# A change to a kernel

A Trainium2 kernel in Tile. Each change is traced through the code before it is run; then its result is given, and at the end why.

## The inputs

From the reference program:

~~~python
D_MODEL = 1024
BATCH = 1
SEQ = 512
DEPTH = 1
CHUNK = 64
Q_BLOCK = 128
PLE_DIM = 256
D_FF = 4 * D_MODEL
EPS = 1e-6
GLA_HEADS = 4
GLA_DK = D_MODEL // 16
GLA_DV = D_MODEL // 8
GLA_GATE_RANK = 16
GLA_TAU = 16.0
GLA_WIDTH = GLA_HEADS * GLA_DV
MLA_HEADS = 8
MLA_NOPE = 64
MLA_ROPE = 32
MLA_V = 64
MLA_QK = MLA_NOPE + MLA_ROPE
MLA_Q_RANK = 256
MLA_KV_RANK = 128
MLA_WIDTH = MLA_HEADS * MLA_V
ROPE_THETA = 10000.0
D_MIX = GLA_WIDTH + MLA_WIDTH
IN_SPLITS = (GLA_HEADS * GLA_DK, GLA_HEADS * GLA_DK, GLA_WIDTH, GLA_GATE_RANK,
             GLA_WIDTH, MLA_Q_RANK, MLA_KV_RANK, MLA_ROPE)
D_IN = (GLA_HEADS * GLA_DK * 2 + GLA_WIDTH * 2 + GLA_GATE_RANK
        + MLA_Q_RANK + MLA_KV_RANK + MLA_ROPE)
DEPTH_2 = 2
N_MIXERS = 2
POOL_WINDOWS = (2, 4, 8, 16)
POOL_GROUPS = len(POOL_WINDOWS)
POOL_GW = D_MODEL // POOL_GROUPS
N_HEADS = 16
HEAD_DIM = D_MODEL // N_HEADS
LEFT_CHUNKS = 8
BAND_CHUNKS = LEFT_CHUNKS + 1
BAND = BAND_CHUNKS * CHUNK
REL_CLIP = 256
def setup_inputs(seed=0):
    out = dict(first_inputs(seed))
    for name, value in second_inputs(seed + 1).items():
        if name != "x":
            out[name + "_2"] = value
    return out
def setup_inputs(seed=0):
    import zlib
    import numpy as np
    out = dict(_drawn_inputs(seed))
    spreads = {}
    factors = {'gla_gate_b': 2.862,
     'mla_q_norm': 5.756,
     'mla_kv_norm': 3.155,
     'qk_norm_q': 5.426,
     'qk_norm_k': 5.377,
     'ple_norm': 4.417,
     'b_ple_gate': 4.48,
     'mix_norm_2': 5.76,
     'ffn_norm_2': 4.712,
     'pool_b_2': 4.63,
     'attn_q_norm_2': 8.0,
     'attn_k_norm_2': 8.0,
     'attn_rel_bias_2': 8.0,
     'ffn_conv_b_2': 6.759}
    for name, (base, spread) in spreads.items():
        noise = np.random.default_rng([zlib.crc32(name.encode()), seed]).standard_normal(out[name].shape)
        drawn = base * np.exp(spread * noise) if base else spread * noise
        out[name] = __import__('jax').numpy.asarray(drawn.astype(out[name].dtype))
    for name, factor in factors.items():
        out[name] = (out[name] * factor).astype(out[name].dtype)
    return out
~~~

## The kernel

This version passes the check below. Parts that the changes do not touch are left out, as marked.

~~~python
from contextlib import ExitStack
import numpy as np
import concourse.bass as bass
import concourse.tile as tile
from concourse import mybir
from concourse._compat import with_exitstack
F32 = mybir.dt.float32
F32R = mybir.dt.float32r
I32 = mybir.dt.int32
AF = mybir.ActivationFunctionType
OP = mybir.AluOpType
AX = mybir.AxisListType
P = 128
T = 512
NT = T // P
DM = 1024
KD = DM // P
FF1 = 4096
FF2 = 2816
EPS = 1e-6
NEG = -1e30
LEVELS = (64, 32, 16, 8, 4, 2, 1)
WINDOWS = (2, 4, 8, 16)
PW = 144
TWO_PI = 6.283185307179586
RC1 = 6.28125
RC2 = 0.00193500518798828125
RC3 = TWO_PI - RC1 - RC2
MAGIC = 12582912.0
def groups(n):
    k = -(-n // 8)
    size = [n // k + (i < n % k) for i in range(k)]
    at, out = 0, []
    for s in size:
        out.append(list(range(at, at + s)))
        at += s
    return out
G1 = groups(FF1 // P)
G2 = groups(FF2 // P)
COLS = {}
ncol = 0
for _name, _n in (
    ("attn_norm", 8), ("mlp_norm", 8), ("ple_norm", 8), ("b_ple", 8), ("mix0", 8), ("mix1", 8), ("ffn0", 8),
    ("ffn1", 8), ("pool_b", 8), ("pool_s", 8), ("q_norm", 2), ("kv_norm", 1), ("mla_gq", 1), ("mla_gk", 1),
    ("att_gq", 1), ("att_gk", 1), ("cw0", 66), ("cw1", 66), ("cb0", 22), ("cb1", 22),
):
    COLS[_name] = ncol
    ncol += _n
class Pace:
    def __init__(self):
        self.free = dict.fromkeys(("tensor", "vector", "scalar", "gpsimd", "sync"), 0.0)
        self.ready, self.open, self.banks, self.table = {}, {}, [0.0] * 8, None
        self.mine, self.step = set(), 0
    def allot(self, tile):
        self.ready[tile.tensor.name] = self.banks.pop(0)
        self.open[tile.tensor.name] = (0, 0.0)
    def give_up(self, n):
        for name in sorted(self.open, key=lambda k: self.open[k][0])[-n:]:
            self.banks.append(self.open.pop(name)[1])
    @staticmethod
    def size(x):
        return int(np.prod(x.shape[1:]))
    def note(self, engine, op, args, kw):
        aps = [x for x in list(args) + list(kw.values()) if hasattr(x, "tensor") and hasattr(x, "free_size")]
        outs = aps[:1] + ([kw["accum_out"]] if kw.get("accum_out") is not None else [])
        ins = aps[1:] + (aps[:1] if op == "copy_predicated" else [])
        n, m = self.size(outs[0]), max([self.size(x) for x in ins], default=0)
        if engine == "tensor":
# ... lines 69 to 72 left out
            else:
                cost = max(0.214, n / 600) * (0.5 if outs[0].shape[0] == 64 else 1)
        elif engine == "vector":
            fast = op in ("tensor_copy", "tensor_scalar") and all(x.space == "SB" or "SB" in str(x.space) for x in aps)
            cost = 0.068 + (m if op == "tensor_reduce" else n) / (1920 if fast else 960)
            if any(n > 1 and x.free_size() == 1 for x in ins):
                cost += 0.063
        elif engine == "scalar":
            cost = 0.09 + n / 1190 + (0.093 if len(outs) > 1 or hasattr(kw.get("scale"), "tensor") else 0)
        elif engine == "gpsimd":
            cost = 0.23 + 0.165 * n if kw.get("op") == OP.pow else 0.1 + n / (350 if ins else 1400)
        else:
            cost = outs[0].shape[0] * n * 4 / 360e3
        if engine == "scalar":
            f = next((str(x) for x in args if isinstance(x, mybir.ActivationFunctionType)), "")
            if any(f.endswith(x) for x in ("Exp", "Ln", "Sin", "Silu", "Sigmoid")) and f != self.table:
                self.table = f
                cost += 1.28
        needs = ins + [x for x in outs if x.tensor.name not in self.mine or engine != "tensor"]
        start = max([self.free[engine]] + [self.ready.get(x.tensor.name, 0.0) for x in needs])
        if engine == "tensor":
# ... lines 94 to 103 left out
    def __init__(self, pace, name, real):
        self.pace, self.name, self.real = pace, name, real
    def __getattr__(self, op):
        call = getattr(self.real, op)
        def issue(*args, **kw):
            self.pace.note(self.name, op, args, kw)
            return call(*args, **kw)
        return issue
class Engines:
    def __init__(self, pace, nc):
        for name in pace.free:
            setattr(self, name, Engine(pace, name, getattr(nc, name)))
class Norm:
    def __init__(self, gain):
        self.gain, self.xs, self.acc, self.count = gain, [None] * KD, None, 0
        self.ms = self.r = self.R = None
    def has(self, k):
        return lambda: self.xs[k] is not None
    def has_r(self):
        return self.r is not None
    def has_row(self):
        return self.R is not None
class Block:
    NS, N3, NSM = 64, 8, 48
    NW, NL = 4, 3
    AHEAD_M, AHEAD_A = (1, 1), (3, 2)
    SLACK = 0.1
    ROOM = 5
    PM, PG = 2, 3
    DEC, SCT = 1, 2
    HELP = 0.0
    def __init__(self, ctx, tc, a):
        self.pace = Pace()
        self.tc, self.nc, self.a = tc, Engines(self.pace, tc.nc), a
        self.sp = ctx.enter_context(tc.tile_pool(name="sp", bufs=1))
        self.pp = ctx.enter_context(tc.tile_pool(name="pp", bufs=1, space=bass.MemoryType.PSUM))
        ctx.enter_context(tc.manual_schedule())
        self.tasks, self.issued = [], 0
        self.units, self.loaded, self.ready_units = [], {}, {}
        self.n_load = self.n_split = self.n_use = self.n_free = 0
        self.banks = 0
        self.done = set()
    def spawn(self, gen, prio):
        self.issued += 1
        self.tasks.append([(prio, self.issued), gen, None])
        self.step(self.tasks[-1])
    def step(self, task):
        try:
            task[2] = next(task[1])
        except StopIteration:
            self.tasks = [u for u in self.tasks if u is not task]
    def drive(self):
        ready = self.pace.ready
        while self.tasks:
            for t in sorted(self.tasks, key=lambda t: t[0]):
                while callable(t[2]) and t[2]() and t in self.tasks:
                    self.step(t)
            able = [(max([ready.get(x.tensor.name, 0.0) for x in t[2]], default=0.0), t) for t in self.tasks
                    if not callable(t[2])]
            if not able:
                if any(callable(t[2]) and t[2]() for t in self.tasks):
                    continue
                assert not self.tasks, "tasks wait for each other"
                return
            now = self.pace.free["tensor"] + self.SLACK
            best = min([(t[0], t) for at, t in able if at <= now], default=None, key=lambda e: e[0])
            self.step(best[1] if best else min(able, key=lambda e: (e[0], e[1][0]))[1])
    def has(self, what):
        return lambda: what in self.done
    def room(self, most=None):
        most = self.ROOM if most is None else most
        return lambda: self.banks <= most
    def slot(self, name, dt=F32, shape=(P, T)):
        return self.sp.tile(list(shape), dt, tag="s2", bufs=self.NS, name=name)
    def slot3(self, name, dt=F32, shape=(P, 768)):
        return self.sp.tile(list(shape), dt, tag="s3", bufs=self.N3, name=name)
    def small(self, name, n, dt=F32):
        return self.sp.tile([P, 16], dt, tag="sm", bufs=self.NSM, name=name)[:, :n]
    def bank(self, name):
        self.banks += 1
        assert self.banks <= 8
        t = self.pp.tile([P, T], F32, tag="ps", bufs=8, name=name)
        self.pace.allot(t)
        return t
    def free(self, n=1):
        self.banks -= n
        self.pace.give_up(n)
    def col(self, name, i=0, rows=slice(0, P)):
        c = COLS[name] + i
        return self.cols[rows, c:c + 1]
    def load_units(self, most=None):
        while self.n_load < min(self.n_split + self.NL, len(self.units)) and (most is None or self.n_load < most):
            src, cols = self.units[self.n_load]
            t = self.sp.tile([P, 1024], F32, tag="ws", bufs=self.NL, name="ws")
            self.nc.sync.dma_start(t[:, :cols], src)
            self.loaded[self.n_load] = t
            self.n_load += 1
    def split_unit(self):
        self.load_units()
        nc, n = self.nc, self.n_split
        cols = self.units[n][1]
        t = self.loaded.pop(n)
        h = self.sp.tile([P, 1024], F32R, tag="wh", bufs=self.NW, name="wh")
        l = self.sp.tile([P, 1024], F32R, tag="wl", bufs=self.NW, name="wl")
# ... lines 208 to 211 left out
        for cs in (slice(0, cols // 2), slice(cols // 2, cols)):
            nc.scalar.activation(h[:, cs], t[:, cs], AF.Copy)
            self.sub(l[:, cs], t[:, cs], h[:, cs].bitcast(F32))
        self.ready_units[n] = h, l
        self.load_units()
    def splitter(self):
        while self.n_split < len(self.units):
            yield lambda: self.n_split - self.n_free < self.NW
            self.load_units()
            yield [self.loaded[self.n_split]] + ([self.freed_by[self.n_split - self.NW]] if self.n_split >= self.NW else [])
            self.split_unit()
    def unit(self, *shape):
        n = self.n_use
        self.n_use += 1
        yield lambda: n in self.ready_units
        cols = self.units[n][1]
        assert cols == shape[0] * shape[1], (cols, shape)
        self.got = tuple(t[:, :cols].rearrange("p (k n) -> p k n", k=shape[0]) for t in self.ready_units.pop(n))
    def used(self, ps):
        self.freed_by.append(ps)
        self.freed.append(self.pace.ready[ps.tensor.name])
        self.n_free += 1
    def sub(self, out, a, b):
        p = self.pace
        n = p.size(out)
        at = max(p.ready.get(x.tensor.name, 0.0) for x in (out, a, b))
        late = [max(p.free[e], at) + n * c for e, c in (("vector", 1 / 960), ("gpsimd", 1 / 420))]
        (self.nc.gpsimd if late[1] + self.HELP < late[0] else self.nc.vector).tensor_sub(out, a, b)
    def mm3(self, out, a, b, start, stop):
        mm = self.nc.tensor.matmul
        mm(out, a[0], b[0], start=start, stop=False, skip_group_check=True)
        mm(out, a[0], b[1], start=False, stop=False, skip_group_check=True)
        mm(out, a[1], b[0], start=False, stop=stop, skip_group_check=True)
    def hilo(self, name, src, scale=None, rows=P, cols=T):
        nc = self.nc
        h, l = self.slot(name + "h", F32R), self.slot(name + "l", F32R)
        hh, ll = h[:rows, :cols], l[:rows, :cols]
        if scale is None:
            nc.scalar.activation(hh, src, AF.Copy)
            nc.vector.tensor_sub(ll, src, hh.bitcast(F32))
        else:
            nc.scalar.activation(hh, src, AF.Copy, scale=scale)
            nc.vector.scalar_tensor_tensor(ll, src, scale, hh.bitcast(F32), op0=OP.mult, op1=OP.subtract)
        return h, l
    def power(self, name, src, n):
        out = self.small(name, n)
        self.nc.gpsimd.tensor_tensor(out, src, self.mhalf[:, :n], op=OP.pow)
        return out
    def fm(self, ps, unit, acts, at=0, n=None):
        n = n or unit[0].shape[1]
        for k in range(n):
            yield lambda: acts[k] is not None
            yield [*unit, *acts[k]]
            self.mm3(ps, (unit[0][:, at + k], unit[1][:, at + k]), acts[k], k == 0, k == n - 1)
    def tm(self, xs, out):
        for u in range(2):
            yield from self.unit(4, 256)
            unit = self.got
            for k in range(4):
                yield lambda: xs[4 * u + k] is not None
                x = xs[4 * u + k]
                for j in range(NT):
                    if j % 2 == 0:
                        yield [*unit, *x]
                    self.mm3(out[j // 2][:, (j % 2) * 256:(j % 2 + 1) * 256],
                             (x[0][:, j * P:(j + 1) * P], x[1][:, j * P:(j + 1) * P]), (unit[0][:, k], unit[1][:, k]),
                             u + k == 0 and j % 2 == 0, u == 1 and k == 3)
            self.used(out[1])
    def prep(self, norm, d, x, row=True):
        yield [x]
        norm.xs[d] = self.hilo("xs", x, scale=self.col(norm.gain, d))
        self.square(norm, x, row)
    def square(self, norm, x, row=True, late=True):
        nc = self.nc
        sq = self.slot("sq")
        nc.scalar.activation(sq, x, AF.Square)
        if norm.acc is None:
            norm.acc = sq
        else:
            (nc.vector if late and norm.count > 5 else nc.gpsimd).tensor_add(norm.acc, norm.acc, sq)
        norm.count += 1
        if norm.count == KD:
            self.spawn(self.stats(norm, row), 1)
    def stats(self, norm, row):
# ... lines 296 to 298 left out
        ps = self.bank("pst")
# ... lines 300 to 302 left out
        norm.acc = None
        norm.ms = self.small("ms", NT)
        nc.vector.tensor_scalar(norm.ms, ps[:, :NT], 1.0 / DM, EPS, op0=OP.mult, op1=OP.add)
        self.free()
        norm.r = self.power("r", norm.ms, NT)
        if not row:
            return
        yield [norm.r]
        dg = self.slot("dg")
        for j in range(NT):
            nc.vector.tensor_scalar(dg[:, j * P:(j + 1) * P], self.ident, norm.r[:, j:j + 1], None, op0=OP.mult)
        yield self.room(7)
        yield [dg]
        ps = self.bank("psr")
        nc.tensor.matmul(ps, self.ones, dg, start=True, stop=True)
        R = self.slot("R")
        nc.scalar.activation(R, ps, AF.Copy)
        self.free()
        norm.R = R
    def add_to(self, m, ps, after):
        yield [ps]
        self.nc.vector.tensor_add(self.x[m], self.x[m], ps)
        self.free()
        after(m)
    def units_mix(self):
        a = self.a
        u = [(a["w_ckv"][0], 1024), (a["w_cq"][0], 1024), (a["w_cq"][1], 1024), (a["w_misc"][0], 512)]
        u += [(a["w_gqk"][i], 1024) for i in range(4)]
        u += [(a["w_gv"][i], 1024) for i in range(4)] + [(a["w_gr"][i], 1024) for i in range(4)]
        u += [(a["w_out"][i], 1024) for i in range(8)]
        return u
    def mix_start(self, norm):
        nc, a = self.nc, self.a
        xin = []
        def load(d):
            t = self.slot("xin")
            nc.sync.dma_start(t, a["xT"][d])
            xin.append(t)
        def split(d):
            norm.xs[d] = self.hilo("xs", xin[d], scale=self.col(norm.gain, d))
        load(0)
        load(1)
        self.load_units(1)
        for d in range(2, KD):
            load(d)
        self.load_units(2)
        nc.sync.dma_start(self.ident, a["c_ident"])
        self.load_units(3)
        split(0)
        split(1)
        self.split_unit()
        for d in range(2, KD):
            split(d)
        self.split_unit()
        for d in range(KD):
            self.square(norm, xin[d], late=False)
        self.split_unit()
        self.wu_in = []
        for src, n in [(a["w_ukv"][0][:, i * 512:(i + 1) * 512], 512) for i in range(2)] + [
                (a["w_uq"][g][:, k * 384:(k + 1) * 384], 384) for g in range(2) for k in range(2)]:
            t = self.slot("wu")
            nc.sync.dma_start(t[:, :n], src)
            self.wu_in.append((t, n))
        self.gla_m = [self.slot(f"gm{i}", F32R) for i in range(3)]
        tmp = []
        for i, n in enumerate((512, 384, 256)):
            t = self.slot("gmf")
            nc.sync.dma_start(t[:, :n], a["c_decay"][:, 512 * i:512 * i + n] if i < 2 else a["c_decay"][:, 896:1152])
            tmp.append((i, n, t))
        self.mask = self.slot("mask", I32)
        nc.sync.dma_start(self.mask[:, :448], a["c_mask"])
        self.rows = self.slot("rows")
        nc.sync.dma_start(self.rows[:, :192], a["g_rows"].partition_broadcast(P))
        self.w2 = self.rows[:, 192:448]
        nc.sync.dma_start(self.w2[32:49], a["gate_w2"])
        pi, inv = self.small("pi", NT, I32), self.small("inv", 16)
        nc.sync.dma_start(pi, a["pos"])
        nc.sync.dma_start(inv, a["c_freq"].partition_broadcast(P))
        def later():
            yield lambda: norm.count == KD
            yield [t for _, _, t in tmp] + [self.rows, pi, inv]
            for i, n, t in tmp:
                nc.vector.tensor_copy(self.gla_m[i][:, :n], t[:, :n])
            self.gkc = self.small("gkc", 1)
            nc.vector.tensor_mul(self.gkc[:96], self.col("mla_gq", rows=slice(0, 96)),
                                 self.col("mla_gk", rows=slice(0, 96)))
            yield from self.rope_tables(pi, inv)
        return later()
    def rope_tables(self, pi, inv):
        nc, v = self.nc, self.nc.vector
        pf = self.small("pf", NT)
        v.tensor_copy(pf, pi)
# ... lines 395 to 409 left out
        self.rope = {}
        for i, key in enumerate("qk"):
            t = self.slot("rope" + key)
            for m, src in enumerate((c, s)):
                dst = t[:, m * 128:(m + 1) * 128].rearrange("p (j h i) -> p j h i", j=NT, h=2)
                g = self.rows[:, 128 + 32 * i:160 + 32 * i].rearrange("p (h i) -> p h i", h=2)
# ... lines 416 to 420 left out
    def latent(self, i, ps, norm):
        nc, v, s = self.nc, self.nc.vector, self.nc.scalar
        yield [ps]
        if i < 3:
# ... lines 425 to 427 left out
        else:
            t = self.slot("misc")
            s.activation(t[:48], ps[:48], AF.Copy)
            yield norm.has_row
            yield [t, norm.R]
# ... lines 433 to 437 left out
    def lat_stats(self, norm):
        nc, v = self.nc, self.nc.vector
        ps = self.bank("pls")
        for g, tiles in enumerate((self.lat[:1], self.lat[1:])):
            for j in range(NT):
                for i, t in enumerate(tiles):
                    nc.tensor.matmul(ps[:, g * NT + j:g * NT + j + 1], t[2][:, j * P:(j + 1) * P], self.ones[:, :1],
                                     start=i == 0, stop=i == len(tiles) - 1, skip_group_check=True)
        ex = self.small("ex", NT)
        v.tensor_scalar(ex, norm.ms, EPS, None, op0=OP.mult)
# ... lines 448 to 456 left out
    def mla_weights(self):
        out = []
        for t, n in self.wu_in:
            yield [t]
            h, l = self.hilo("wu", t[:, :n], cols=n)
            out.append((h[:, :n], l[:, :n]))
        self.wu, self.wu_in = out, None
    def rotate(self, out, src, tab, j, n):
        v = self.nc.vector
        C, S = (t[:, j] if j is not None else t for t in tab)
# ... lines 467 to 469 left out
        if j is not None:
            C = C[:, None, :].to_broadcast([P, n, 32])
            S = S[:, None, :].to_broadcast([P, n, 32])
# ... lines 473 to 480 left out
        yield [t[2] for t in self.lat]
# ... lines 482 to 484 left out
        ps = self.bank("pkr")
# ... lines 486 to 646 left out
        def finish():
            yield lambda: count[1] == NT
            yield [ob]
            self.att[pr] = self.hilo("om", ob)
            self.free()
# ... lines 652 to 659 left out
        def finish(i, ps):
            yield norm.has_row
            yield [ps, norm.R]
            t = self.slot("gqk")
            if i < 2:
                v.scalar_tensor_tensor(t, ps, 0.125, norm.R, op0=OP.mult, op1=OP.mult)
            else:
                v.tensor_mul(t, ps, norm.R)
            self.free()
            (self.gq if i < 2 else self.gk)[i % 2] = t
# ... lines 670 to 698 left out
    def gla(self):
# ... lines 700 to 823 left out
        def finish(j, po):
            js = slice(j * P, (j + 1) * P)
            yield self.has("g")
            yield [po]
            sq = self.slot("osq")
            s.activation(sq, po, AF.Square)
            yield [sq]
            ss = self.small("oss", 4)
            v.tensor_reduce(ss, sq.rearrange("p (h i) -> p h i", h=4), axis=AX.X, op=OP.add)
            v.tensor_scalar(ss, ss, 1.0 / 128, EPS, op0=OP.mult, op1=OP.add)
            ro = self.power("ro", ss, 4)
            yield [ro]
            on = self.slot("on")
            for hd in range(4):
                hs = slice(hd * P, (hd + 1) * P)
                v.scalar_tensor_tensor(on[:, hs], po[:, hs], ro[:, hd:hd + 1], self.gg[j][:, hs], op0=OP.mult, op1=OP.mult)
            yield self.room(7)
            yield [on]
            if self.og is None:
                self.og = [(self.slot("ogh", F32R), self.slot("ogl", F32R)) for h in range(4)]
            ps = self.bank("pot")
            for hd in range(4):
                nc.tensor.transpose(ps[:, hd * P:(hd + 1) * P], on[:, hd * P:(hd + 1) * P], self.ident)
            for hd in range(4):
                s.activation(self.og[hd][0][:, js], ps[:, hd * P:(hd + 1) * P], AF.Copy)
            for hd in range(4):
                v.tensor_sub(self.og[hd][1][:, js], ps[:, hd * P:(hd + 1) * P], self.og[hd][0][:, js].bitcast(F32))
            self.free()
            out.append(j)
            if len(out) == NT:
                self.done.add("gla")
        self.og = None
# ... lines 856 to 859 left out
        for j in range(NT):
            yield lambda: j in sct
            got = dec.pop(j)
            if j + 1 < NT:
# ... lines 864 to 868 left out
                kd = self.slot("kd")
                s.activation(kd[:, :256], ps[:, :256], AF.Copy)
                self.free()
            yield self.room(7)
            yield [sct[j]] + ([state] if j else [])
            po = self.bank("po")
            for hd in range(4):
                hs = slice(hd * P, (hd + 1) * P)
                nc.tensor.matmul(po[:, hs], sct[j][:, hs], self.vg[j][:, hs], start=hd == 0, stop=False, skip_group_check=True)
                if j and hd % 2:
                    fs = slice((hd - 1) * P, (hd + 1) * P)
                    nc.tensor.matmul(po[:, fs], got[hd // 2][2][:, :P], state[:, fs], start=False, stop=True,
                                     skip_group_check=True)
            del sct[j]
            ou = self.slot("ou")
            s.activation(ou, po, AF.Copy)
            self.free()
            self.spawn(finish(j, ou), self.PG)
            if j + 1 < NT:
# ... lines 888 to 905 left out
                state = new
    def part_out(self, acts, after=lambda m: None):
        n = len(acts)
        for u in range(n):
            yield from self.unit(8, 128)
            unit = self.got
            for i in range(8 // n):
                yield self.room()
                ps = self.bank("pw")
                yield from self.fm(ps, unit, acts, i * n, n)
                if i == 8 // n - 1:
                    self.used(ps)
                self.spawn(self.add_to(8 // n * u + i, ps, after), 0)
    def load_x(self, name):
        tiles = [self.slot(name) for d in range(KD)]
        for d in range(KD):
            self.nc.sync.dma_start(tiles[d], self.a["xT"][d])
        return tiles
    def mix(self, norm, after):
        self.att = [None] * 4
        self.lat, self.kr_raw, self.gl, self.wu = [None] * 3, None, None, None
        self.gq, self.gk = [None] * 2, [None] * 2
        later = self.mix_start(norm)
        self.spawn(self.splitter(), 0)
        self.spawn(later, 4)
        self.spawn(self.mla_weights(), 5)
        self.spawn(self.mla(norm), self.PM)
        self.spawn(self.gla(), self.PG)
        for i in range(4):
            n = 128 if i < 3 else 64
            yield from self.unit(8, n)
            unit = self.got
            yield self.room()
            ps = self.bank("pl")
            yield from self.fm(ps if i < 3 else ps[:64], unit, norm.xs)
            self.used(ps)
            self.spawn(self.latent(i, ps, norm), 0)
        yield from self.gla_inputs(norm)
        yield norm.has_r
        yield from self.gla_values(norm)
        norm.xs = unit = None
        self.x = self.load_x("x")
        yield lambda: None not in self.att[:2]
        yield from self.part_out(self.att[:2])
        yield self.has("gla")
        yield from self.part_out(self.og)
        yield lambda: None not in self.att
        yield from self.part_out(self.att[2:], after)
        self.att = self.og = self.gg = self.vg = self.gq = self.gk = None
    def units_mlp(self):
        a = self.a
        ups = [[(a["w_up"][i], 1024) for i in g] for g in G1]
        downs = [[(a["w_down"][gi * 8 + m], len(g) * 128) for m in range(KD)] for gi, g in enumerate(G1)]
        return self.weave(ups, downs)
    @staticmethod
    def weave(ups, downs):
        out = list(ups[0])
        for i in range(1, len(ups)):
            out += ups[i] + downs[i - 1]
        return out + downs[-1]
    def down(self, acts, after):
        for m in range(KD):
            yield from self.unit(len(acts), 128)
            unit = self.got
            yield self.room()
            ps = self.bank("pdn")
            yield from self.fm(ps, unit, acts)
            self.used(ps)
            self.spawn(self.add_to(m, ps, after), 0)
    def product(self, norm, name, finish):
        yield from self.unit(8, 128)
        unit = self.got
        yield self.room()
        ps = self.bank(name)
        yield from self.fm(ps, unit, norm.xs)
        self.used(ps)
        self.spawn(finish(ps), 0)
    def mlp(self, norm, after):
        v, s = self.nc.vector, self.nc.scalar
        def finish(acts, i, ps):
            yield norm.has_row
            yield [ps, norm.R]
            t = self.slot3("ht")[:, :T]
            v.scalar_tensor_tensor(t, ps, 0.0, norm.R, op0=OP.max, op1=OP.mult)
            self.free()
            yield [t]
            s.activation(t, t, AF.Square)
            acts[i] = self.hilo("h", t)
        pend = None
        for gi, g in enumerate(G1):
            acts = [None] * len(g)
            for i in range(len(g)):
                yield from self.product(norm, "pup", lambda ps, acts=acts, i=i: finish(acts, i, ps))
            if gi == len(G1) - 1:
                norm.xs = None
                self.spawn(self.load_p(), 5)
            if pend is not None:
                yield from self.down(pend, lambda m: None)
            pend = acts
        yield from self.down(pend, after)
    def units_ple(self):
        a = self.a
        u = [(a["w_proj"][0], 1024), (a["w_proj"][1], 1024)]
        return u + [(a["w_gate1"][i], 1024) for i in range(8)]
    def load_p(self):
        self.ph = [None] * 2
        for d in range(2):
            t = self.slot("pin")
            self.nc.sync.dma_start(t, self.a["pT"][d])
            yield [t]
            self.ph[d] = self.hilo("ph", t)
    def ple(self, norm, after):
        v, s = self.nc.vector, self.nc.scalar
        proj = [None] * KD
        def keep(m, ps):
            yield [ps]
            proj[m] = self.slot("proj")
            s.activation(proj[m], ps, AF.Copy)
            self.free()
        for u in range(2):
            yield from self.unit(8, 128)
            unit = self.got
            for m in range(4):
                yield self.room()
                ps = self.bank("ppj")
                yield from self.fm(ps, unit, self.ph, 2 * m, 2)
                if m == 3:
                    self.used(ps)
                self.spawn(keep(4 * u + m, ps), 0)
        self.ph = None
        def finish(m, ps):
            yield norm.has_row
            yield [ps, norm.R]
            t = self.slot3("gt")[:, :T]
            v.tensor_mul(t, ps, norm.R)
            self.free()
            yield [t]
            s.activation(t, t, AF.Sigmoid, bias=self.col("b_ple", m))
            yield [t]
            v.tensor_mul(t, t, proj[m])
            v.tensor_add(self.x[m], self.x[m], t)
            proj[m] = None
            after(m)
        for m in range(KD):
            yield from self.product(norm, "pgt", lambda ps, m=m: finish(m, ps))
        norm.xs = None
    def units_pool(self):
        return [(self.a["w_pool"][i], 1024) for i in range(2)]
    def pool(self, norm, after):
        nc, v, s = self.nc, self.nc.vector, self.nc.scalar
        pm = []
        for i in range(3):
            t = self.slot("pm")
            pm.append(t)
            nc.sync.dma_start(t[:, :3 * PW], self.a["c_pool"][i])
        def pmat(g, first):
            c = 2 * g + (1 if first else 0)
            return pm[c // 3][:, (c % 3) * PW:(c % 3 + 1) * PW]
# ... lines 1064 to 1068 left out
        def keep(g, b, ps):
            yield [ps]
            for c in range(2):
                s.activation(us[2 * b + c][g // 2][:, (g % 2) * 256:(g % 2 + 1) * 256], ps[:, c * 256:(c + 1) * 256], AF.Copy)
            self.free()
            kept[0] += 1
# ... lines 1075 to 1092 left out
        norm.xs = None
        yield lambda: kept[0] == 8 and norm.has_r()
        yield [norm.r]
        for i in range(2):
            for j in range(NT):
                v.tensor_scalar(us[j][i], us[j][i], norm.r[:, j:j + 1], None, op0=OP.mult)
        def finish(m, ps):
            yield [ps]
            t = self.slot3("pt")[:, :T]
            s.activation(t, ps, AF.Identity, scale=self.col("pool_s", m), bias=sb[:, m:m + 1])
            self.free()
            yield [t]
            v.tensor_add(self.x[m], self.x[m], t)
            after(m)
        for m in range(KD):
            yield self.room()
            yield [us[j][m // 4] for j in range(NT)] + pm
# ... lines 1110 to 1115 left out
    def units_ffn(self, L):
        a = self.a
        ups = [sum(([(a[f"w_fg{L}"][i], 1024), (a[f"w_fv{L}"][i], 1024)] for i in g), []) for g in G2]
        downs = [[(a[f"w_fo{L}_{gi}"][m], len(g) * 128) for m in range(KD)] for gi, g in enumerate(G2)]
        return self.weave(ups, downs)
    def ffn(self, L, norm, after):
        v, s = self.nc.vector, self.nc.scalar
        cw = [lambda i, t=t: self.col(f"cw{L}", t * 22 + i) for t in range(3)]
        def gate(i, ps, got):
# ... lines 1125 to 1137 left out
        def value(ps, got, acts, i):
            yield norm.has_row
            yield [ps, norm.R]
            t = self.slot("fv")
            v.tensor_mul(t, ps, norm.R)
            self.free()
            yield lambda: got
            yield [t, *got]
            v.tensor_mul(t, t, got[0])
            acts[i] = self.hilo("y", t)
        pend = None
        for gi, g in enumerate(G2):
            acts = [None] * len(g)
            for n, i in enumerate(g):
                got = []
                yield from self.product(norm, "pf", lambda ps, i=i, got=got: gate(i, ps, got))
                yield from self.product(norm, "pf", lambda ps, n=n, got=got, acts=acts: value(ps, got, acts, n))
            if gi == len(G2) - 1:
                norm.xs = None
            if pend is not None:
                yield from self.down(pend, lambda m: None)
            pend = acts
        yield from self.down(pend, after)
    def units_att(self):
        a = self.a
        u = []
        for g in range(4):
            for w in ("w_v", "w_q", "w_k"):
                u += [(a[w][2 * g + i], 1024) for i in range(2)]
        return u + [(a["w_o"][i], 1024) for i in range(8)]
    def attention(self, norm, after):
        nc, v, s = self.nc, self.nc.vector, self.nc.scalar
        self.att, self.qk, self.va, self.heads, self.free_heads = [None] * 8, {}, {}, {}, 2
        gc = self.small("agc", 1)
        v.scalar_tensor_tensor(gc, self.col("att_gq"), 8.0, self.col("att_gk"), op0=OP.mult, op1=OP.mult)
        ex = []
        def heads():
            for pr in range(8):
                g = pr // 2
                yield lambda: all((g, w, b) in self.qk for w in range(2) for b in range(2)) and self.free_heads > 0
                self.free_heads -= 1
                tiles = []
# ... lines 1180 to 1189 left out
        def norms(g, w, b, ps):
# ... lines 1191 to 1193 left out
            if w == 0:
                s.activation(t, ps, AF.Copy)
                self.free()
            yield lambda: ex
# ... lines 1198 to 1209 left out
        def keep(g, b, ps):
            yield norm.has_r
            if not ex:
                ex.append(self.small("aex", NT))
                v.tensor_scalar(ex[0], norm.ms, 64.0 * EPS, None, op0=OP.mult)
            yield [ps, norm.r]
            t = self.slot("aqkv")
            for c in range(2):
                cs = slice(c * 256, (c + 1) * 256)
                s.activation(t[:, cs], ps[:, cs], AF.Copy, scale=norm.r[:, 2 * b + c:2 * b + c + 1])
            self.free()
            self.va[g, b] = t
        def pairs():
            def load(pr):
                tiles = []
                for h in range(2):
                    tiles.append(self.slot("bias"))
                    nc.sync.dma_start(tiles[h], self.a["rel"][2 * pr + h])
                return tiles
            ahead = load(0)
            for pr in range(8):
                bias, ahead = ahead, load(pr + 1) if pr < 7 else None
                yield bias
                for e in bias:
                    nc.gpsimd.memset(e[:64, T - 64:], NEG)
                yield lambda: pr in self.heads and (pr // 2, 0) in self.va and (pr // 2, 1) in self.va
                yield from self.attend(
                    pr, lambda k, h, pr=pr: self.va[pr // 2, k // 2][:, (k % 2) * 256 + (pr % 2 * 2 + h) * 64:][:, :64],
                    lambda t, pr=pr: self.qk[pr // 2, 0, t // 2][1][:, (t % 2) * 4 + pr % 2 * 2:][:, :2], bias, "a", *self.AHEAD_A)
        self.spawn(heads(), 2)
        self.spawn(pairs(), 2)
        for g in range(4):
            for w in (2, 0, 1):
                yield self.room(self.ROOM - 1)
                pss = [self.bank("paq") for b in range(2)]
                yield from self.tm(norm.xs, pss)
                for b in range(2):
                    self.spawn(keep(g, b, pss[b]) if w == 2 else norms(g, w, b, pss[b]), 0)
        norm.xs = None
        yield lambda: None not in self.att[:4]
        yield from self.part_out(self.att[:4])
        yield lambda: None not in self.att[:6]
        yield from self.part_out(self.att[4:6])
        yield lambda: None not in self.att
        yield from self.part_out(self.att[6:], after)
        self.att = self.va = self.qk = None
    STAGES = ("mix", "mlp", "ple", "pool", "ffn0", "att", "ffn1")
    GAIN = dict(mix="attn_norm", mlp="mlp_norm", ple="ple_norm", pool="mix0", ffn0="ffn0", att="mix1", ffn1="ffn1")
    def everything(self, stages):
        nc, a = self.nc, self.a
        units = dict(mix=self.units_mix, mlp=self.units_mlp, ple=self.units_ple, pool=self.units_pool,
                     ffn0=lambda: self.units_ffn(0), att=self.units_att, ffn1=lambda: self.units_ffn(1))
        for st in stages:
            self.units += units[st]()
        self.freed, self.freed_by = [], []
        self.cols = self.sp.tile([P, ncol], F32, tag="cols", name="cols")
        nc.sync.dma_start(self.cols, a["cols"])
        self.ident = self.sp.tile([P, P], F32, tag="ident", name="ident")
        self.ones = self.sp.tile([P, P], F32, tag="ones", name="ones")
        nc.vector.memset(self.ones, 1.0)
        self.halves = self.sp.tile([P, 2], F32, tag="halves", name="halves")
        nc.vector.memset(self.halves, 0.0)
        for c in range(2):
            nc.vector.memset(self.halves[c * 64:(c + 1) * 64, c:c + 1], 1.0)
        self.mhalf = self.sp.tile([P, 8], F32, tag="mhalf", name="mhalf")
        nc.vector.memset(self.mhalf, -0.5)
        warm = self.small("warm", 1)
        nc.scalar.activation(warm, self.ones[:, :1], AF.Copy)
        self.spawn(self.main(stages), 9)
        self.drive()
    def main(self, stages):
        run = dict(mix=self.mix, mlp=self.mlp, ple=self.ple, pool=self.pool, att=self.attention,
                   ffn0=lambda *x: self.ffn(0, *x), ffn1=lambda *x: self.ffn(1, *x))
        rows = dict(pool=False, att=False)
        norm = Norm(self.GAIN[stages[0]])
        if stages[0] != "mix":
            self.nc.sync.dma_start(self.ident, self.a["c_ident"])
            self.x = self.load_x("x")
            self.spawn(self.splitter(), 0)
            for d in range(KD):
                self.spawn(self.prep(norm, d, self.x[d], rows.get(stages[0], True)), 0)
            if stages[0] == "ple":
                self.spawn(self.load_p(), 0)
        for i, st in enumerate(stages):
            if i + 1 < len(stages):
                nxt = Norm(self.GAIN[stages[i + 1]])
                row = rows.get(stages[i + 1], True)
                def after(m, nxt=nxt, row=row):
                    self.spawn(self.prep(nxt, m, self.x[m], row), 0)
            else:
                nxt = None
                def after(m):
                    self.nc.sync.dma_start(self.a["out"][m], self.x[m])
            yield from run[st](norm, after)
            norm = nxt
@with_exitstack
def block_kernel(ctx: ExitStack, tc: tile.TileContext, arrays, stages=Block.STAGES):
    Block(ctx, tc, arrays).everything(stages)
def pack_fm(w, kts):
    k, m = w.shape
    t = w.reshape(k // P, P, m // P, P)[kts]
    return np.ascontiguousarray(t.transpose(2, 1, 0, 3)).reshape(m // P, P, len(kts) * P)
def pack_tm(w, n=512, ks=2):
    k, m = w.shape
    t = w.reshape(k // (ks * P), ks, P, m // n, n)
    return np.ascontiguousarray(t.transpose(3, 0, 2, 1, 4)).reshape(-1, P, ks * n)
def pack_parts(w, parts):
    out = []
    for kts in parts:
        t, n = pack_fm(w, kts), 8 // len(kts)
        out.append(t.reshape(-1, n, P, len(kts) * P).transpose(0, 2, 1, 3).reshape(-1, P, 8 * P))
    return np.ascontiguousarray(np.concatenate(out))
def decay_matrix():
    j, i = np.arange(P)[:, None], np.arange(P)[None, :]
    out = []
    for h in LEVELS:
        m = (i // (2 * h)) * 2 * h + h - 1
        right = (i // h) % 2 == 1
        out.append(np.where(right, (j > m) & (j <= i), (j > i) & (j <= m)))
    out += [j <= i, j > i]
    return np.concatenate(out, 1).astype(np.float32)
def level_mask():
    s = np.arange(P)[:, None]
    out = []
    for h in LEVELS:
        t = np.arange(P).reshape(-1, 2, h)[:, 1, :].reshape(1, -1)
        out.append((s // (2 * h) == t // (2 * h)) & ((s // h) % 2 == 0))
    return np.concatenate(out, 1).astype(np.int32)
def pool_matrices():
    s, t = np.arange(P)[:, None], np.arange(PW)[None, :]
    out = np.zeros((9, P, PW), np.float32)
    for g, w in enumerate(WINDOWS):
        for first in range(2):
            cnt = np.minimum(t + 1, w) if first else np.full_like(t, w)
            m = np.where((s <= t) & (s > t - w), np.float32(1) / cnt.astype(np.float32), np.float32(0))
            out[2 * g + first] = m - (s == t)
    return np.ascontiguousarray(out.reshape(3, 3, P, PW).transpose(0, 2, 1, 3)).reshape(3, P, 3 * PW)
def columns(v):
    return v.reshape(-1, P).T
def lay_out(x, p, positions, attn_norm, w_in, gla_gate_w2, gla_gate_b, gla_out_norm, mla_q_norm, mla_w_uq, mla_kv_norm,
            mla_w_ukv, qk_norm_q, qk_norm_k, w_out, mlp_norm, w_mlp_up, w_mlp_down, ple_norm, w_ple_gate, b_ple_gate,
            w_ple_proj, mix_norm_2, ffn_norm_2, pool_w_2, pool_b_2, pool_scale_2, attn_wqkv_2, attn_q_norm_2,
            attn_k_norm_2, attn_rel_bias_2, attn_wo_2, ffn_w_gate_2, ffn_w_val_2, ffn_conv_w_2, ffn_conv_b_2, ffn_w_out_2):
    o = {}
    f = np.float32
    o["xT"] = np.ascontiguousarray(x[0].T).reshape(KD, P, T)
    o["pT"] = np.ascontiguousarray(p[0, 0].T).reshape(2, P, T)
    o["pos"] = np.ascontiguousarray(positions[0].reshape(NT, P).T)
    w = w_in[0]
    gq, gk, gv, gl, gr, cq, ckv, kr = np.split(w, np.cumsum([256, 256, 512, 16, 512, 256, 128]), axis=1)
    all8 = list(range(8))
    o["w_ckv"], o["w_cq"] = pack_fm(ckv, all8), pack_fm(cq, all8)
    misc = np.concatenate([kr, gl, np.zeros((DM, 16), f)], 1)
    o["w_misc"] = np.ascontiguousarray(misc.reshape(8, P, 64).transpose(1, 0, 2)).reshape(1, P, 512)
    o["w_gqk"] = np.concatenate([pack_fm(gq, all8), pack_fm(gk, all8)])
    o["w_gv"], o["w_gr"] = pack_tm(gv, 256, 4), pack_tm(gr, 256, 4)
    ukv = mla_w_ukv[0].reshape(P, 8, 2, 64).transpose(0, 2, 1, 3)
    o["w_ukv"] = np.ascontiguousarray(ukv).reshape(1, P, 1024)
    o["w_uq"] = np.ascontiguousarray(mla_w_uq[0].reshape(2, P, 2, 384).transpose(2, 1, 0, 3)).reshape(2, P, 768)
    o["gate_w2"] = np.concatenate([gla_gate_w2[0], gla_gate_b[0][None]], 0)
    o["g_rows"] = np.concatenate([gla_out_norm[0], qk_norm_q[0, 64:], qk_norm_k[0, 64:]])
    o["c_freq"] = (f(10000.0) ** (-np.arange(0, 32, 2, dtype=f) / f(32))).astype(f)
    o["w_out"] = pack_parts(w_out[0], [[4, 5], [0, 1, 2, 3], [6, 7]])
    o["w_up"] = pack_fm(w_mlp_up[0], all8)
    o["w_down"] = np.concatenate([pack_fm(w_mlp_down[0], g) for g in G1])
    o["w_gate1"] = pack_fm(w_ple_gate[0], all8)
    proj = pack_fm(w_ple_proj[0], [0, 1])
    o["w_proj"] = np.ascontiguousarray(proj.reshape(2, 4, P, 256).transpose(0, 2, 1, 3)).reshape(2, P, 1024)
    o["w_pool"] = np.ascontiguousarray(pool_w_2[0].reshape(2, 2, 2, P, 256).transpose(0, 3, 1, 2, 4)).reshape(2, P, 1024)
    for L in range(2):
        o[f"w_fg{L}"], o[f"w_fv{L}"] = pack_fm(ffn_w_gate_2[L], all8), pack_fm(ffn_w_val_2[L], all8)
        for gi, g in enumerate(G2):
            o[f"w_fo{L}_{gi}"] = pack_fm(ffn_w_out_2[L], g)
    q, k, v = np.split(attn_wqkv_2[0], 3, axis=1)
    o["w_q"], o["w_k"], o["w_v"] = pack_tm(q, 256, 4), pack_tm(k, 256, 4), pack_tm(v, 256, 4)
    o["w_o"] = pack_parts(attn_wo_2[0], [[0, 1, 2, 3], [4, 5], [6, 7]])
    rel = np.clip(np.arange(P)[:, None] - np.arange(T)[None, :] + 384, -256, 256) + 256
    o["rel"] = np.ascontiguousarray(attn_rel_bias_2[0][:, rel])
    cols = np.zeros((P, ncol), f)
    c96 = np.zeros((2, P), f)
    c96[:, 64:] = 1
    c96[0, :64], c96[1, :64] = qk_norm_q[0, :64], qk_norm_k[0, :64]
    for name, val in (
        ("attn_norm", attn_norm[0]), ("mlp_norm", mlp_norm[0]), ("ple_norm", ple_norm[0]), ("b_ple", b_ple_gate[0]),
        ("mix0", mix_norm_2[0]), ("mix1", mix_norm_2[1]), ("ffn0", ffn_norm_2[0]), ("ffn1", ffn_norm_2[1]),
        ("pool_b", pool_b_2[0]), ("pool_s", pool_scale_2[0]), ("q_norm", mla_q_norm[0]), ("kv_norm", mla_kv_norm[0]),
        ("mla_gq", c96[0]), ("mla_gk", c96[1]), ("att_gq", np.tile(attn_q_norm_2[0], 2)),
        ("att_gk", np.tile(attn_k_norm_2[0], 2)), ("cw0", ffn_conv_w_2[0].reshape(-1)), ("cw1", ffn_conv_w_2[1].reshape(-1)),
        ("cb0", ffn_conv_b_2[0]), ("cb1", ffn_conv_b_2[1]),
# ... lines 1399 to 1407 left out
def kernel(**inputs):
# ... lines 1409 to 1413 left out
    for name, a in laid.items():
        arrays[f"in_{name}"] = a
        aps[name] = nc.dram_tensor(f"in_{name}", a.shape, mybir.dt.from_np(a.dtype), kind="ExternalInput").ap()
    aps["out"] = nc.dram_tensor("out_0_dram", (KD, P, T), F32, kind="ExternalOutput").ap()
# ... lines 1418 to 1423 left out
~~~

## The check

Each version is built for the chip and then run in the instruction-level simulator with its race detector on. The run must end, and the outputs must be finite and agree with the reference within bounds. A version can fail by a data race, a semaphore race, a deadlock, NaN or inf, wrong values, a read of memory that it has not written, or a refusal by the build. The simulator fills memory that was never written with NaN and refuses most reads of bytes that still belong to an earlier tile. Tile gives a tile its slot at its first write; tiles of one tag take their slots in the order in which the code first writes them, while other ready work may be reordered; a deadlock over slots is found when the kernel is built. The race detector takes semaphore waits and drains, with what follows from them, as order. Queue order serves between TensorE's matmuls and transposes, except in the row-tile case below; on another engine it does not order a compute instruction's write after an earlier compute instruction's read, whatever the distance. It also counts as data races, when nothing orders them, two engines on one PSUM bank and 32-partition quadrant, reads included; two matmuls from different row tiles of one tiling mode into one bank and quadrant; and two Pool instructions in which different Q7 cores both read or both write the same 16 partitions, the cores being counted from each operand's start partition. A wait on an engine's compute instruction covers its earlier compute instructions. Most reads of SBUF or PSUM bytes last written under another tensor's name are refused, padding included.

## Change 1, to the kernel above

~~~diff
--- before.py
+++ after.py
@@ -329,8 +329,8 @@
         u = [(a["w_ckv"][0], 1024), (a["w_cq"][0], 1024), (a["w_cq"][1], 1024), (a["w_misc"][0], 512)]
         u += [(a["w_gqk"][i], 1024) for i in range(4)]
         u += [(a["w_gv"][i], 1024) for i in range(4)] + [(a["w_gr"][i], 1024) for i in range(4)]
-        u += [(a["w_out"][i], 1024) for i in range(8)]
-        return u
+        out = [(a["w_out"][i], 1024) for i in range(8)]
+        return u + out[:2] + (self.units_project() if self.early else []) + out[2:]
     def mix_start(self, norm):
         nc, a = self.nc, self.a
         xin = []
@@ -947,6 +947,8 @@
         self.x = self.load_x("x")
         yield lambda: None not in self.att[:2]
         yield from self.part_out(self.att[:2])
+        if self.early:
+            yield from self.project()
         yield self.has("gla")
         yield from self.part_out(self.og)
         yield lambda: None not in self.att
@@ -998,15 +1000,15 @@
                 yield from self.product(norm, "pup", lambda ps, acts=acts, i=i: finish(acts, i, ps))
             if gi == len(G1) - 1:
                 norm.xs = None
-                self.spawn(self.load_p(), 5)
             if pend is not None:
                 yield from self.down(pend, lambda m: None)
             pend = acts
         yield from self.down(pend, after)
     def units_ple(self):
         a = self.a
-        u = [(a["w_proj"][0], 1024), (a["w_proj"][1], 1024)]
-        return u + [(a["w_gate1"][i], 1024) for i in range(8)]
+        return [(a["w_gate1"][i], 1024) for i in range(8)]
+    def units_project(self):
+        return [(self.a["w_proj"][i], 1024) for i in range(2)]
     def load_p(self):
         self.ph = [None] * 2
         for d in range(2):
@@ -1014,13 +1016,13 @@
             self.nc.sync.dma_start(t, self.a["pT"][d])
             yield [t]
             self.ph[d] = self.hilo("ph", t)
-    def ple(self, norm, after):
-        v, s = self.nc.vector, self.nc.scalar
+    def project(self):
+        self.spawn(self.load_p(), 5)
         proj = [None] * KD
         def keep(m, ps):
             yield [ps]
             proj[m] = self.slot("proj")
-            s.activation(proj[m], ps, AF.Copy)
+            self.nc.scalar.activation(proj[m], ps, AF.Copy)
             self.free()
         for u in range(2):
             yield from self.unit(8, 128)
@@ -1032,7 +1034,10 @@
                 if m == 3:
                     self.used(ps)
                 self.spawn(keep(4 * u + m, ps), 0)
-        self.ph = None
+        self.ph, self.proj = None, proj
+    def ple(self, norm, after):
+        v, s = self.nc.vector, self.nc.scalar
+        proj, self.proj = self.proj, None
         def finish(m, ps):
             yield norm.has_row
             yield [ps, norm.R]
@@ -1259,6 +1264,9 @@
         nc, a = self.nc, self.a
         units = dict(mix=self.units_mix, mlp=self.units_mlp, ple=self.units_ple, pool=self.units_pool,
                      ffn0=lambda: self.units_ffn(0), att=self.units_att, ffn1=lambda: self.units_ffn(1))
+        self.early = "mix" in stages and "ple" in stages
+        if "ple" in stages and not self.early:
+            self.units += self.units_project()
         for st in stages:
             self.units += units[st]()
         self.freed, self.freed_by = [], []
@@ -1288,8 +1296,8 @@
             self.spawn(self.splitter(), 0)
             for d in range(KD):
                 self.spawn(self.prep(norm, d, self.x[d], rows.get(stages[0], True)), 0)
-            if stages[0] == "ple":
-                self.spawn(self.load_p(), 0)
+        if "ple" in stages and not self.early:
+            yield from self.project()
         for i, st in enumerate(stages):
             if i + 1 < len(stages):
                 nxt = Norm(self.GAIN[stages[i + 1]])
~~~

### Trace

1. Hunks in order.
 - `units_mix`: the weight list becomes 16 units, two `w_out`, two `w_proj`, six `w_out` (tags `ws`, `wh`, `wl`).
 - `mix`: `yield from self.project()` after `part_out(self.att[:2])`.
 - `mlp`: the `load_p` spawn goes away.
 - `units_ple`/`units_project`: the `w_proj` units leave the ple list.
 - `project`: a new generator made of the first half of `ple`. It spawns `load_p` and writes `pin`, `ph` and eight `proj` tiles (tag `s2`, 64 slots) through banks `ppj`.
 - `ple`: takes `self.proj`.
 - `everything`/`main`: the `early` flag, and an alternative path for stage lists without `mix`.

2. Does the consumption order of units match the list? With both stages present, `early` is true, and it is set before `units[st]()` is called. The earlier units are 4 + 4 + 8 = 16. `part_out(self.att[:2])` has n = 2, so it takes two units, `w_out[0:2]`. `project` takes two, `w_proj[0:2]`. `part_out(self.og)` takes four and `part_out(self.att[2:], after)` takes two, which are `w_out[2:8]`. Every shape of these `w_out` and `w_proj` units gives 8 × 128 = 1024 columns, so the assertion in `unit` holds. `ple` then consumes eight `w_gate1` units. The order agrees.

3. Could `project` read `self.ph` before it exists? `spawn` steps the generator at once, so `self.ph = [None] * 2` and the first DMA are issued before the loop. `fm` holds that list and yields `lambda: acts[k] is not None` before each read. Each `ph[d]` is filled by `hilo` on both planes over all 512 columns. When `self.ph, self.proj = None, proj` runs, the last `fm` has already used `ph[1]`, so `load_p` has ended and will not index `None`.

4. Are the `proj` entries present when `ple` reads them? Each `keep` waits on its bank and then assigns `proj[m]`. `ple` runs after the whole `mlp`, and the list object is the same one. The `self.nc.scalar.activation` write is the old copy from PSUM to SBUF, which ScalarE may do. `main` calls `project` only when `early` is false, so there is no second call.

5. PSUM banks: `yield self.room()` admits a new bank only with at most 5 open, and each `keep` frees one. The last `ps` of each unit goes to `self.used`. The counts balance at eight banks and eight frees.

6. What does the longer life of `proj` cost? The old code wrote `proj` inside `ple`, when the mlp activations were gone. Now eight `s2` slots stay occupied from the middle of `mix` through all of `mlp`, until `finish` in `ple` does `v.tensor_mul(t, t, proj[m])`. `x` also lives in `s2` from `mix` to the end, so slots are not tied to a strict rotation. What matters is the number of tiles live at once against `NS` = 64.

7. Count in `mlp`. `G1 = groups(32)` gives four groups of eight. Live tiles of tag `s2`:
 - `x`: 8.
 - `norm.xs`: eight pairs from `hilo`, 16, kept until the last group's products.
 - `norm.R`: 1, read by every `finish`.
 - `proj`: 8, new.
 - acts of a group: eight pairs, 16.
 The temporary `ht` is in `s3` and does not count.
 First trip (gi = 0): 8 + 16 + 1 + 8 + 16 = 49, which fits.

8. Second trip (gi = 1). `pend` is group 0 with 16 slots. The eight products of group 1 are issued before `yield from self.down(pend, lambda m: None)`, and each `finish` writes `acts[i] = self.hilo("h", t)`. With all eight pairs present the sum is 8 + 16 + 1 + 8 + 16 + 16 = 65. Without the change it was 57. The high plane of `acts[7]` is the 64th tile and its low plane the 65th.

9. Can `pend` give up a slot before that low plane is issued? Every `down` step m runs `fm` over all eight pairs, so each pair is last read in m = 7. One m is 8 × 3 matmuls of 512 columns, and eight of them are 192 matmuls. `finish(7)` has priority 0, and needs only `ps` of the last product and then `t`. `drive` prefers it over the main task (priority 9) as soon as its inputs are ready, so it is issued near the start of `down`, far ahead of m = 7. `norm.xs` cannot help: it is needed by groups 2 and 3, and `R` likewise. `x` and `proj` are needed later still. The pace model has no gate on `s2` slots; `room` counts only banks.

10. What happens to the 65th write? It is `nc.vector.tensor_sub(ll, src, hh.bitcast(F32))` on VectorE, and its slot can come only from a tile of `pend` after the later matmuls of `down`. Those matmuls need weight planes from `split_unit`, whose `self.sub` goes to VectorE or GpSimd, and free banks from `add_to`, whose `tensor_add` is on VectorE. `down` opens eight `pdn` banks under `room()`, so it cannot reach m = 7 without some `add_to`. Those are issued behind the blocked subtraction. The kernel enters `tc.manual_schedule()`, so the written order on each engine is presumably kept; the Trainium skill states VectorE's queue to be strict FIFO. The cycle is: the low plane waits for `pend`, `pend` waits for `down`, `down` waits for `add_to` behind the low plane.

11. Could reordering of other ready work break it? If `add_to` and the splits were allowed ahead of the held subtraction, `down` could finish and the slot would return. The hand-driven schedule makes that unlikely, though the printed lines do not settle it.

12. The pressure in `mix` also rises, by `pin`, `ph` and `proj` beside the tiles of attention and the gated part. Many of those allocations are left out, so no total is formed. Any other tiles kept on `self`, such as the rope tables, would only add to the 65.

13. Forecast: no data fault appears, since unit order, names and shapes agree. The deciding point is 65 live `s2` tiles against 64 slots in the second group of `mlp`, with the release behind the blocked VectorE instruction. A deadlock over slots, found at build time, is expected.

Verdict before the run: it deadlocks (chance of passing: 14 in 100).

### Result

The version deadlocked.

~~~text
DeadlockException: Deadlock detected!
Tile ws_4007 (needed by I-4008, InstDMACopy from kernel.py::110) is waiting for a slot of tag 'ws' (without tag= or offset=, a tile's tag is its name) of pool 'sp' (bufs=3); all of that tag's slots are held by ws_3887, ws_3927, ws_3967.
Tile hl_3985 (needed by I-3987, InstTensorTensor from kernel.py::110) is waiting for a slot of tag 's2' of pool 'sp' (bufs=64); all of that tag's slots are held by R_3385, hh_3405, hh_3430, hh_3464, hh_3504, hh_3544, hh_3584, hh_3624, hh_3664, hh_3704, hh_3744, hh_3784, hh_3824, hh_3864, hh_3904, hh_3944, hh_3984, hl_3406, hl_3431, hl_3465, hl_3505, hl_3545, hl_3585, hl_3625, hl_3665, hl_3705, hl_3745, hl_3785, hl_3825, hl_3865, hl_3905, hl_3945, proj_2864, proj_2885, proj_2917, proj_2938, proj_2950, proj_2959, proj_2978, proj_3016, x_2483, x_2484, x_2485, x_2486, x_2487, x_2488, x_2489, x_249 [cut]
If the tiles on a line above must be live at the same time, raise bufs= for their tag or give some of them another tag.
  line 1426, in kernel: with tile.TileContext(nc) as tc:
~~~

## Trying a fix

Step 8 found it. `hl_3985` is its 65th tile; `NS` gives 64. The printed holders include R, 16 `hh`, 15 `hl` and 8 `proj`; the list is cut within `x`. Another slot is needed: `proj` must outlive `mlp`. `ws_4007` likely waits behind it.

~~~diff
--- before.py
+++ after.py
@@ -125,5 +125,5 @@
         return self.R is not None
 class Block:
-    NS, N3, NSM = 64, 8, 48
+    NS, N3, NSM = 65, 8, 48
     NW, NL = 4, 3
     AHEAD_M, AHEAD_A = (1, 1), (3, 2)
~~~

With 65 slots the last low plane of group 1 gets its place, and `down` can release group 0 before group 2 needs slots. Later trips peak no higher. The printed pools and single tiles come to about 201 KiB per partition, so 2 KiB more should fit the roughly 208 KiB usable. The risk is a left-out tile with its own tag, or a later stage that needs more; both look small. Chance of passing: 84 in 100.

The patched version passed the check.

The pass confirms that one more slot of `s2` ends the deadlock; the patched version was not run on a chip. The patch cures the fault and keeps the early `proj`. It gives up 2 KiB per partition and leaves no spare slot at the peak of 65. That the full `ws` tag stands behind the low plane was a guess: the pass, with `NL` unchanged, shows that `ws` was not short on its own, but does not show the link itself. That left-out tiles leave room was a guess too, and the pass bears it out, since the build placed 65 slots.

## Why change 1 failed

The rule is the `bufs` of the tag `s2`, set by `NS` in the code: tiles of `s2` live at one time may not exceed it. What protected the loop before was the place of the `proj` writes: they stood in `ple`, after `mlp` had given up its activations, so the same two overlapping groups peaked at 57.

On a chip. The build stops while the instructions are being ordered, so no program exists and nothing reaches a chip.

The trace in hindsight. The forecast was right. Step 8 decided it: its count holds, and the blocked tile is the low plane it named. The pass with one slot more bears out that the shortage was a single tile.

Step 10's bank link does not hold as a wait: `room()` counts banks only as work is issued, the eight `pdn` tiles could take all eight banks with no `add_to` carried out, and the message names no `ps` wait. The other wait it prints is on `ws`, which fits the step's other link, the weight splits. Its "presumably kept" was a guess; step 11's doubt is settled only in so far as no reordering saved the build.

Step 12 rested on left-out lines, and its last sentence is not borne out: being kept on `self` does not hold a slot, no rope table is among the printed holders, and 65 slots were enough.

To carry over. When a change produces tiles earlier and keeps them through another stage, add their number to that stage's peak of live tiles under the same tag, counting both overlapping groups of a pipelined loop, and compare with `bufs`.
